# Rebalancing the odd mixer's depthwise convolution: more taps of the fourth channel tile on the TensorEngine, with the third head-pair iteration widened to match

A Trainium2 kernel in raw Bass, reviewed for correctness before it was run.

## The reference

~~~python
import math
import jax
import jax.numpy as jnp
from jax import lax
import numpy as np
D_MODEL = 1024
BATCH = 1
SEQ = 512
DEPTH = 2
N_ATTN_HEADS = 8
HEAD_DIM = 64
ATTN_WIDTH = N_ATTN_HEADS * HEAD_DIM
LRU_WIDTH = D_MODEL // 2
LRU_BLOCKS = 8
LRU_BLOCK = LRU_WIDTH // LRU_BLOCKS
LRU_CONV = 4
LRU_C = 8.0
CONV_WIDTH = D_MODEL // 2
CONV_KERNEL = 31
MOBA_BLOCK = 256
MOBA_TOPK = 3
MOBA_QCHUNK = 64
IDX_HEADS = 8
IDX_DIM = 64
DSA_TOPK_MAX = 256
DSA_QCHUNK = 128
REL_BUCKETS = 32
REL_MAX_EXACT = REL_BUCKETS // 2
REL_MAX_DIST = 128
D_FF = 2816
EPS = 1e-6
NEG = -1e30
EVEN_SPLITS = (LRU_WIDTH, LRU_WIDTH, ATTN_WIDTH, ATTN_WIDTH, ATTN_WIDTH)
ODD_SPLITS = (2 * CONV_WIDTH, ATTN_WIDTH, ATTN_WIDTH, ATTN_WIDTH, IDX_HEADS * IDX_DIM, IDX_DIM, IDX_HEADS)
kernel_name = 'hybrid_rglru_moba_conformer_dsa_macaron'
def _split(z, sizes):
    idx = list(np.cumsum(sizes)[:-1])
    return jnp.split(z, idx, axis=-1)
def rms_norm(x, g):
    xf = x.astype(jnp.float32)
    y = xf * lax.rsqrt(jnp.mean(xf * xf, axis=-1, keepdims=True) + EPS)
    return (y * g.astype(jnp.float32)).astype(x.dtype)
def layer_norm(x, g, b):
    xf = x.astype(jnp.float32)
    mu = jnp.mean(xf, axis=-1, keepdims=True)
    var = jnp.mean(jnp.square(xf - mu), axis=-1, keepdims=True)
    y = (xf - mu) * lax.rsqrt(var + EPS)
    return (y * g.astype(jnp.float32) + b.astype(jnp.float32)).astype(x.dtype)
def swiglu(x, w_gate, w_up, w_down):
    return (jax.nn.silu(x @ w_gate) * (x @ w_up)) @ w_down
def causal_depthwise_conv(x, w, b):
    width = w.shape[0]
    y = lax.conv_general_dilated(
        x, w[:, None, :].astype(x.dtype), window_strides=(1,), padding=[(width - 1, 0)],
        dimension_numbers=('NWC', 'WIO', 'NWC'), feature_group_count=x.shape[-1])
    return y + b.astype(x.dtype)
def rel_bucket(dist):
    n = jnp.maximum(dist, 0)
    nf = jnp.maximum(n, 1).astype(jnp.float32)
    large = REL_MAX_EXACT + (jnp.log(nf / REL_MAX_EXACT) / math.log(REL_MAX_DIST / REL_MAX_EXACT)
                             * (REL_BUCKETS - REL_MAX_EXACT)).astype(jnp.int32)
    large = jnp.minimum(large, REL_BUCKETS - 1)
    return jnp.where(n < REL_MAX_EXACT, n, large)
def head_rms(x, g):
    return rms_norm(x, g)
def _lru_combine(e1, e2):
    a1, b1 = e1
    a2, b2 = e2
    return a1 * a2, a2 * b1 + b2
def rg_lru(x, w_a, b_a, w_x, b_x, lam):
    bsz, seq, width = x.shape
    xb = x.reshape(bsz, seq, LRU_BLOCKS, LRU_BLOCK)
    r = jax.nn.sigmoid(jnp.einsum('bsgi,gij->bsgj', xb, w_a).reshape(bsz, seq, width) + b_a)
    i = jax.nn.sigmoid(jnp.einsum('bsgi,gij->bsgj', xb, w_x).reshape(bsz, seq, width) + b_x)
    log_a = -LRU_C * r.astype(jnp.float32) * jax.nn.softplus(-lam.astype(jnp.float32))
    a = jnp.exp(log_a)
    mult = jnp.sqrt(-jnp.expm1(2.0 * log_a))
    u = mult * (i * x).astype(jnp.float32)
    _, h = lax.associative_scan(_lru_combine, (a, u), axis=1)
    return h.astype(x.dtype)
def moba_attention(q, k, v, rel_bias):
    bsz, seq, nh, hd = q.shape
    nb = -(-seq // MOBA_BLOCK)
    pad = nb * MOBA_BLOCK - seq
    qh = q.transpose(0, 2, 1, 3)
    kh = jnp.pad(k.transpose(0, 2, 1, 3), ((0, 0), (0, 0), (0, pad), (0, 0)))
    vh = jnp.pad(v.transpose(0, 2, 1, 3), ((0, 0), (0, 0), (0, pad), (0, 0)))
    kblk = kh.reshape(bsz, nh, nb, MOBA_BLOCK, hd)
    vblk = vh.reshape(bsz, nh, nb, MOBA_BLOCK, hd)
    kmean = jnp.mean(kblk.astype(jnp.float32), axis=3).astype(k.dtype)
    topk = min(MOBA_TOPK, nb)
    scale = hd ** -0.5
    bidx = jnp.arange(bsz)[:, None, None, None]
    hidx = jnp.arange(nh)[None, :, None, None]
    h5 = jnp.arange(nh)[None, :, None, None, None]
    offs = jnp.arange(MOBA_BLOCK)
    blk_ids = jnp.arange(nb)
    def chunk(t0):
        qc = lax.dynamic_slice_in_dim(qh, t0, MOBA_QCHUNK, axis=2)
        t = t0 + jnp.arange(MOBA_QCHUNK)
        own = t0 // MOBA_BLOCK
        gate = jnp.einsum('bhcd,bhnd->bhcn', qc, kmean).astype(jnp.float32)
        gate = jnp.where(blk_ids < own, gate, NEG)
        _, sel = lax.top_k(gate, topk)
        valid = jnp.arange(topk) < own
        ksel = kblk[bidx, hidx, sel]
        vsel = vblk[bidx, hidx, sel]
        s_pos = sel[..., None] * MOBA_BLOCK + offs
        lsel = jnp.einsum('bhcd,bhcjsd->bhcjs', qc, ksel).astype(jnp.float32) * scale
        lsel = lsel + rel_bias[rel_bucket(t[None, None, :, None, None] - s_pos), h5].astype(jnp.float32)
        lsel = jnp.where(valid[:, None], lsel, NEG)
        kown = lax.dynamic_slice_in_dim(kh, own * MOBA_BLOCK, MOBA_BLOCK, axis=2)
        vown = lax.dynamic_slice_in_dim(vh, own * MOBA_BLOCK, MOBA_BLOCK, axis=2)
        s_own = own * MOBA_BLOCK + offs
        lown = jnp.einsum('bhcd,bhsd->bhcs', qc, kown).astype(jnp.float32) * scale
        lown = lown + rel_bias[rel_bucket(t[:, None] - s_own[None, :])].transpose(2, 0, 1).astype(jnp.float32)
        lown = jnp.where(s_own[None, :] <= t[:, None], lown, NEG)
        logits = jnp.concatenate([lsel.reshape(bsz, nh, MOBA_QCHUNK, topk * MOBA_BLOCK), lown], axis=-1)
        p = jax.nn.softmax(logits, axis=-1).astype(v.dtype)
        psel = p[..., :topk * MOBA_BLOCK].reshape(bsz, nh, MOBA_QCHUNK, topk, MOBA_BLOCK)
        pown = p[..., topk * MOBA_BLOCK:]
        return (jnp.einsum('bhcjs,bhcjsd->bhcd', psel, vsel)
                + jnp.einsum('bhcs,bhsd->bhcd', pown, vown))
    starts = jnp.arange(seq // MOBA_QCHUNK) * MOBA_QCHUNK
    outs = lax.map(chunk, starts)
    return outs.transpose(1, 0, 3, 2, 4).reshape(bsz, seq, nh * hd)
def dsa_attention(q, k, v, qi, ki, wi, rel_bias):
    bsz, seq, nh, hd = q.shape
    n_sel = min(DSA_TOPK_MAX, seq // 4)
    qchunk = min(DSA_QCHUNK, seq)
    scale = hd ** -0.5
    idx_scale = IDX_DIM ** -0.5 * IDX_HEADS ** -0.5
    bidx = jnp.arange(bsz)[:, None, None]
    key_pos = jnp.arange(seq)
    def chunk(t0):
        t = t0 + jnp.arange(qchunk)
        qic = lax.dynamic_slice_in_dim(qi, t0, qchunk, axis=1)
        wic = lax.dynamic_slice_in_dim(wi, t0, qchunk, axis=1)
        sc = jax.nn.relu(jnp.einsum('bchd,bsd->bchs', qic, ki).astype(jnp.float32))
        isc = jnp.einsum('bchs,bch->bcs', sc, wic.astype(jnp.float32)) * idx_scale
        isc = jnp.where(key_pos[None, None, :] <= t[None, :, None], isc, NEG)
        _, sel = lax.top_k(isc, n_sel)
        valid = sel <= t[None, :, None]
        ksel = k[bidx, sel]
        vsel = v[bidx, sel]
        qc = lax.dynamic_slice_in_dim(q, t0, qchunk, axis=1)
        logit = jnp.einsum('bchd,bckhd->bhck', qc, ksel).astype(jnp.float32) * scale
        bias = rel_bias[rel_bucket(t[None, :, None] - sel)].transpose(0, 3, 1, 2).astype(jnp.float32)
        logit = jnp.where(valid[:, None], logit + bias, NEG)
        p = jax.nn.softmax(logit, axis=-1).astype(v.dtype)
        return jnp.einsum('bhck,bckhd->bchd', p, vsel)
    starts = jnp.arange(seq // qchunk) * qchunk
    outs = lax.map(chunk, starts)
    return outs.transpose(1, 0, 2, 3, 4).reshape(bsz, seq, nh * hd)
def even_mixer(h, w_in, conv_w, conv_b, ra_w, ra_b, ix_w, ix_b, lam, q_norm, k_norm, w_out, rel_bias):
    bsz, seq, _ = h.shape
    gate, xr, q, k, v = _split(h @ w_in, EVEN_SPLITS)
    xr = causal_depthwise_conv(xr, conv_w, conv_b)
    ya = rg_lru(xr, ra_w, ra_b, ix_w, ix_b, lam) * jax.nn.gelu(gate)
    q = head_rms(q.reshape(bsz, seq, N_ATTN_HEADS, HEAD_DIM), q_norm)
    k = head_rms(k.reshape(bsz, seq, N_ATTN_HEADS, HEAD_DIM), k_norm)
    v = v.reshape(bsz, seq, N_ATTN_HEADS, HEAD_DIM)
    yb = moba_attention(q, k, v, rel_bias)
    return jnp.concatenate([ya, yb], axis=-1) @ w_out
def odd_mixer(h, w_in, dw_w, dw_b, ln_g, ln_b, q_norm, k_norm, w_out, rel_bias):
    bsz, seq, _ = h.shape
    glu, q, k, v, qi, ki, wi = _split(h @ w_in, ODD_SPLITS)
    ca, cg = jnp.split(glu, 2, axis=-1)
    c = ca * jax.nn.sigmoid(cg)
    c = causal_depthwise_conv(c, dw_w, dw_b)
    c = jax.nn.silu(layer_norm(c, ln_g, ln_b))
    q = head_rms(q.reshape(bsz, seq, N_ATTN_HEADS, HEAD_DIM), q_norm)
    k = head_rms(k.reshape(bsz, seq, N_ATTN_HEADS, HEAD_DIM), k_norm)
    v = v.reshape(bsz, seq, N_ATTN_HEADS, HEAD_DIM)
    qi = qi.reshape(bsz, seq, IDX_HEADS, IDX_DIM)
    yd = dsa_attention(q, k, v, qi, ki, wi, rel_bias)
    return jnp.concatenate([c, yd], axis=-1) @ w_out
def setup_inputs(seed: int = 0) -> dict:
    key = jax.random.key(seed)
    ks = iter(jax.random.split(key, 40))
    n_even = (DEPTH + 1) // 2
    n_odd = DEPTH // 2
    def nrm(shape, fan_in):
        return jax.random.normal(next(ks), shape, jnp.float32) * fan_in ** -0.5
    def gain(shape):
        return 1.0 + 0.02 * jax.random.normal(next(ks), shape, jnp.float32)
    def bias(shape):
        return 0.01 * jax.random.normal(next(ks), shape, jnp.float32)
    x = jax.random.normal(next(ks), (BATCH, SEQ, D_MODEL), jnp.float32)
    rel_bias = 0.2 * jax.random.normal(next(ks), (REL_BUCKETS, N_ATTN_HEADS), jnp.float32)
    ffn1_norm = gain((DEPTH, D_MODEL))
    ffn1_w_gate = nrm((DEPTH, D_MODEL, D_FF), D_MODEL)
    ffn1_w_up = nrm((DEPTH, D_MODEL, D_FF), D_MODEL)
    ffn1_w_down = nrm((DEPTH, D_FF, D_MODEL), D_FF)
    mix_norm = gain((DEPTH, D_MODEL))
    ffn2_norm = gain((DEPTH, D_MODEL))
    ffn2_w_gate = nrm((DEPTH, D_MODEL, D_FF), D_MODEL)
    ffn2_w_up = nrm((DEPTH, D_MODEL, D_FF), D_MODEL)
    ffn2_w_down = nrm((DEPTH, D_FF, D_MODEL), D_FF)
    ev_w_in = nrm((n_even, D_MODEL, sum(EVEN_SPLITS)), D_MODEL)
    ev_conv_w = nrm((n_even, LRU_CONV, LRU_WIDTH), LRU_CONV)
    ev_conv_b = bias((n_even, LRU_WIDTH))
    ev_ra_w = nrm((n_even, LRU_BLOCKS, LRU_BLOCK, LRU_BLOCK), LRU_BLOCK)
    ev_ra_b = bias((n_even, LRU_WIDTH))
    ev_ix_w = nrm((n_even, LRU_BLOCKS, LRU_BLOCK, LRU_BLOCK), LRU_BLOCK)
    ev_ix_b = bias((n_even, LRU_WIDTH))
    a0 = jax.random.uniform(next(ks), (n_even, LRU_WIDTH), jnp.float32, 0.9, 0.999)
    s = a0 ** (1.0 / LRU_C)
    ev_lambda = jnp.log(s) - jnp.log1p(-s)
    ev_q_norm = gain((n_even, HEAD_DIM))
    ev_k_norm = gain((n_even, HEAD_DIM))
    ev_w_out = nrm((n_even, LRU_WIDTH + ATTN_WIDTH, D_MODEL), LRU_WIDTH + ATTN_WIDTH)
    od_w_in = nrm((n_odd, D_MODEL, sum(ODD_SPLITS)), D_MODEL)
    od_dw_w = nrm((n_odd, CONV_KERNEL, CONV_WIDTH), CONV_KERNEL)
    od_dw_b = bias((n_odd, CONV_WIDTH))
    od_ln_g = gain((n_odd, CONV_WIDTH))
    od_ln_b = bias((n_odd, CONV_WIDTH))
    od_q_norm = gain((n_odd, HEAD_DIM))
    od_k_norm = gain((n_odd, HEAD_DIM))
    od_w_out = nrm((n_odd, CONV_WIDTH + ATTN_WIDTH, D_MODEL), CONV_WIDTH + ATTN_WIDTH)
    return {
        'x': x, 'rel_bias': rel_bias,
        'ffn1_norm': ffn1_norm, 'ffn1_w_gate': ffn1_w_gate, 'ffn1_w_up': ffn1_w_up, 'ffn1_w_down': ffn1_w_down,
        'mix_norm': mix_norm,
        'ffn2_norm': ffn2_norm, 'ffn2_w_gate': ffn2_w_gate, 'ffn2_w_up': ffn2_w_up, 'ffn2_w_down': ffn2_w_down,
        'ev_w_in': ev_w_in, 'ev_conv_w': ev_conv_w, 'ev_conv_b': ev_conv_b, 'ev_ra_w': ev_ra_w, 'ev_ra_b': ev_ra_b,
        'ev_ix_w': ev_ix_w, 'ev_ix_b': ev_ix_b, 'ev_lambda': ev_lambda, 'ev_q_norm': ev_q_norm,
        'ev_k_norm': ev_k_norm, 'ev_w_out': ev_w_out,
        'od_w_in': od_w_in, 'od_dw_w': od_dw_w, 'od_dw_b': od_dw_b, 'od_ln_g': od_ln_g, 'od_ln_b': od_ln_b,
        'od_q_norm': od_q_norm, 'od_k_norm': od_k_norm, 'od_w_out': od_w_out,
    }
def reference(x, rel_bias,
              ffn1_norm, ffn1_w_gate, ffn1_w_up, ffn1_w_down,
              mix_norm,
              ffn2_norm, ffn2_w_gate, ffn2_w_up, ffn2_w_down,
              ev_w_in, ev_conv_w, ev_conv_b, ev_ra_w, ev_ra_b, ev_ix_w, ev_ix_b, ev_lambda,
              ev_q_norm, ev_k_norm, ev_w_out,
              od_w_in, od_dw_w, od_dw_b, od_ln_g, od_ln_b, od_q_norm, od_k_norm, od_w_out):
    for i in range(DEPTH):
        h = rms_norm(x, ffn1_norm[i])
        x = x + 0.5 * swiglu(h, ffn1_w_gate[i], ffn1_w_up[i], ffn1_w_down[i])
        h = rms_norm(x, mix_norm[i])
        j = i // 2
        if i % 2 == 0:
            x = x + even_mixer(h, ev_w_in[j], ev_conv_w[j], ev_conv_b[j], ev_ra_w[j], ev_ra_b[j],
                               ev_ix_w[j], ev_ix_b[j], ev_lambda[j], ev_q_norm[j], ev_k_norm[j],
                               ev_w_out[j], rel_bias)
        else:
            x = x + odd_mixer(h, od_w_in[j], od_dw_w[j], od_dw_b[j], od_ln_g[j], od_ln_b[j],
                              od_q_norm[j], od_k_norm[j], od_w_out[j], rel_bias)
        h = rms_norm(x, ffn2_norm[i])
        x = x + 0.5 * swiglu(h, ffn2_w_gate[i], ffn2_w_up[i], ffn2_w_down[i])
    return x
_drawn_inputs = setup_inputs
def setup_inputs(seed=0):
    import zlib
    import numpy as np
    out = dict(_drawn_inputs(seed))
    spreads = {}
    factors = {'ffn1_norm': 3.775,
     'mix_norm': 3.387,
     'ffn2_norm': 4.449,
     'ev_ra_b': 8.0,
     'ev_ix_b': 8.0,
     'ev_q_norm': 8.0,
     'ev_k_norm': 8.0,
     'od_dw_b': 8.0,
     'od_ln_g': 6.632,
     'od_ln_b': 8.0,
     'od_q_norm': 8.0,
     'od_k_norm': 8.0}
    for name, (base, spread) in spreads.items():
        noise = np.random.default_rng([zlib.crc32(name.encode()), seed]).standard_normal(out[name].shape)
        drawn = base * np.exp(spread * noise) if base else spread * noise
        out[name] = jnp.asarray(drawn.astype(out[name].dtype))
    for name, factor in factors.items():
        out[name] = (out[name] * factor).astype(out[name].dtype)
    return out
~~~

## The kernel before

This version passed the check below.

Parts that the change does not touch are left out, as marked.

~~~python
from contextlib import ExitStack
import numpy as np
import concourse.bass as bass
from concourse import mybir
F32 = mybir.dt.float32
F32R = mybir.dt.float32r
ALU = mybir.AluOpType
ACT = mybir.ActivationFunctionType
AX_X = mybir.AxisListType.X
ds = bass.ds
P = 128
T = 512
TT = T // P
D = 1024
KT = D // P
DFF = 2816
FT = DFF // P
GROUPS = (8, 8, 6)
UNIT = KT * P
RAW = 4
EPS = 1e-6
NEG = -1e30
HEADS = 8
HD = 64
BUCKETS = 32
TAPS = 4
DW_TAPS = 31
TE_TAPS = (16, 24, 16, 16)
VE_TAPS = [DW_TAPS - n for n in TE_TAPS]
LRU_C = 8.0
GLU_FIRST = 2
ROWS_AFTER = {m: (0, 2, 0, 2) for m in range(2, 8)}
FIRST_ROW = {m: sum(sum(ROWS_AFTER[k]) for k in range(2, m)) for m in ROWS_AFTER}
IDX_TAPS = (3, 3, 3, 3, 3)
ROW_TAPS = {4: 2}
ROW_ROUNDS = {4: 3, 5: 4, 6: 4, 7: 5}
CONV_ROUNDS = (5, 5)
PAIR_ROUNDS = ((4, 3, 3, 3, 3, 1), (2, 2, 1, 0, 0))
PAIR_TAPS = ((1, 1, 0, 0, 0, 0), (2, 2, 2, 4, 4), (4, 4, 4, 4, 3))
TAP_ORDER = [*[(0, TE_TAPS[0] + k) for k in range(VE_TAPS[0])], (1, TE_TAPS[1]), (1, TE_TAPS[1] + 1), (2, TE_TAPS[2]), (3, TE_TAPS[3]),
             *[(1, TE_TAPS[1] + k) for k in range(2, VE_TAPS[1])], *[(j, TE_TAPS[j] + k) for j in (2, 3) for k in range(1, VE_TAPS[j])]]
SKEW = 640
FFN_UNITS = 2 * FT + len(GROUPS) * KT
EVEN_IN = 5
IDX_IN = 5
GLU_IN = 8
EARLY = {"even": (4, 5, 0, 1, 2, 6), "odd": (4, 5, 0, 1, 2, 3, 6)}
READY = {"even": 4, "odd": 2}
LATE = {"even": (3, 7), "odd": (7,)}
SPLIT_TILES = 4
X_AFTER = ((0, 1), (2, 3), (4, 5), (6,), (7,))
OUT_UNITS = KT + 1
CONV_UNITS = [n // KT for n in TE_TAPS]
ODD_IN = [3 + n for n in CONV_UNITS[1:]] + [3]
ODD_SLOTS = [max(5, n) for n in ODD_IN]
EVEN_UNITS = 4 * EVEN_IN + OUT_UNITS
ODD_FIRST = IDX_IN + GLU_IN + CONV_UNITS[0]
ODD_BASE = [ODD_FIRST + sum(ODD_IN[:i]) for i in range(5)]
ODD_UNITS = ODD_BASE[4] + OUT_UNITS
PHASES = ("ffn", "even", "ffn", "ffn", "odd", "ffn")
PHASE_UNITS = {"ffn": FFN_UNITS, "even": EVEN_UNITS, "odd": ODD_UNITS}
UNIT_BASE = [sum(PHASE_UNITS[p] for p in PHASES[:i]) for i in range(len(PHASES) + 1)]
NUNITS = UNIT_BASE[-1]
ODD_START = UNIT_BASE[PHASES.index("odd")]
ODD_END = ODD_START + ODD_UNITS
ODD_RAW = 3
ODD_SLOT = (1, 2, 0)
def in_odd(n):
    return type(n) is int and ODD_START <= n < ODD_END
def odd_before(slot):
    return sum(m % RAW == slot for m in range(ODD_START, ODD_END))
X_UPDATES = {"ffn": len(GROUPS) * KT, "even": 0, "odd": 0}
X_BASE = [sum(X_UPDATES[p] for p in PHASES[:i]) for i in range(len(PHASES) + 1)]
LATE_BASE = [sum(SPLIT_TILES - 1 for p in PHASES[:i] if p in LATE) for i in range(len(PHASES) + 1)]
FFN_BASE = [FT * PHASES[:i].count("ffn") for i in range(len(PHASES) + 1)]
VEC_SIZES = (("norm", len(PHASES) * KT), ("conv_w", 4 * TAPS), ("conv_b", 4), ("ra_b", 4), ("ix_b", 4),
             ("lam", 4), ("ev_q", 1), ("ev_k", 1), ("dw_w", 4 * DW_TAPS), ("dw_b", 4), ("ln_g", 4),
             ("ln_b", 4), ("od_q", 1), ("od_k", 1))
COL = {}
NVEC = 0
for _name, _n in VEC_SIZES:
    COL[_name] = NVEC
    NVEC += _n
def build(nc, xt_in, w_stream, vec_in, bd_in, relb_in, onehot_in, ident_in, out):
    with ExitStack() as ctx:
        top = [(nc.sbuf_base + 31) // 32 * 32]
        def sb(name, shape, dt=F32, at=None):
            size = int(np.prod(shape[1:])) * 4
            if at is None:
                at, top[0] = top[0], top[0] + (size + 31) // 32 * 32
            return nc.alloc_sbuf_tensor_at(name, shape, dt, offset=at)
        def sem(name):
            return ctx.enter_context(nc.semaphore(name))
        xt = sb("xt", [P, KT * T])
# ... lines 95 to 168 left out
        skew = nc.dram_tensor("skew", [HEADS, P, SKEW], F32).ap()
        ps_s = ctx.enter_context(nc.psum_tensor("ps_s", [P, 2, T], F32))
        ps_t = ctx.enter_context(nc.psum_tensor("ps_t", [P, 2, T], F32))
        ps_unit = ctx.enter_context(nc.psum_tensor("ps_unit", [P, 2, T], F32))
        ps_misc = ctx.enter_context(nc.psum_tensor("ps_misc", [P, T], F32))
        ps_y = ctx.enter_context(nc.psum_tensor("ps_y", [P, T], F32))
# ... lines 175 to 266 left out
        relu_done = sem("relu_done")
        isc_done = sem("isc_done")
        top_done = sem("top_done")
        cut_done = sem("cut_done")
        sel_done = sem("sel_done")
        qi_hi_done = sem("qi_hi_done")
        qi_lo_done = sem("qi_lo_done")
        glu_sig_done = sem("glu_sig_done")
        glu_done = sem("glu_done")
        dw_done = sem("dw_done")
        c_hi_done = sem("c_hi_done")
        c_lo_done = sem("c_lo_done")
        mean_mm = sem("mean_mm")
        ln_add_done = sem("ln_add_done")
        cen_done = sem("cen_done")
        cen_sq_done = sem("cen_sq_done")
        var_mm = sem("var_mm")
        ln_std_done = sem("ln_std_done")
        ln_rcol_done = sem("ln_rcol_done")
        ln_diag_done = sem("ln_diag_done")
        ln_bc_done = sem("ln_bc_done")
        ln_inv_done = sem("ln_inv_done")
        scaled_done = sem("scaled_done")
        cy_done = sem("cy_done")
        ln_chain = sem("ln_chain")
        gq_done = sem("gq_done")
        causal_done = sem("causal_done")
        table_loaded = sem("table_loaded")
        stored = sem("stored")
        block = ctx.enter_context(nc.Block())
        def odd_lo(n):
            return (w_lo_3rd[:, :], w_lo[:, 1, :], w_lo[:, 0, :])[(n - ODD_START) % ODD_RAW]
        def on_dve(a, r):
            return a >= 4 and r > 1
        def turned_at(h, t):
            return 7 * h + (3, 4, 0, 3)[t]
        def scores_read(a, r):
            rows = [(b, q) for b in range(a + 1) for q in range(8) if (b, q) <= (a, r) and on_dve(b, q) == on_dve(a, r)]
            return masked_done if on_dve(a, r) else scaled_q_done, len(rows)
        def xt_tile(d):
            return xt[:, ds(d * T, T)]
        def out_base(i):
            return UNIT_BASE[i + 1] - OUT_UNITS
        ps_norm = ps_unit[:, out_base(PHASES.index("odd")) % 2, :] if "odd" in PHASES else None
        def late(i, d, of_late, of_unit):
            if d < SPLIT_TILES - 1:
                return of_late, LATE_BASE[i] + d + 1
            return of_unit, out_base(i) + d + 2
        def late_bank(i, d):
            if d < SPLIT_TILES:
                return (ps_s, ps_t)[d // 2][:, d % 2, :]
            return ps_unit[:, (out_base(i) + d + 1) % 2, :]
        def gate_bank(j, which):
            return ps_misc[:, :] if (j, which) == (3, 1) else ps_y[:, :]
        def pair_step(it, u):
            return u if ODD_SLOTS[it] == 5 or u < 4 else 9 - u
        def gain(col, d):
            return vec[:, ds(COL[col] + d, 1)]
        @block.sync
        def _(sp):
            def load(n, slot):
                sp.dma_start(raw[:, slot, :], w_stream[ds(n, 1), :, :].rearrange("a p c -> (a p) c")).then_inc(w_landed[slot], 16)
            load(0, 0)
            for d in range(1, KT):
                sp.dma_start(xt_tile(d), xt_in[d]).then_inc(x_landed[d], 16)
                if d == 3:
                    load(1, 1)
            for n in range(2, RAW):
                load(n, n)
            sp.dma_start(ident[:, :], ident_in).then_inc(c_landed, 16)
            sp.dma_start(relb, relb_in).then_inc(c_landed, 16)
            sp.dma_start(onehot, onehot_in).then_inc(c_landed, 16)
            sp.dma_start(bd_raw, bd_in).then_inc(c_landed, 16)
            def odd_used(n):
                k = n - ODD_START
                sp.wait_ge(w_hi_done, n + 1)
                sp.wait_ge(lo_landed[k % ODD_RAW], 16 * (k // ODD_RAW + 1))
            def odd_load(n):
                k, slot = n - ODD_START, ODD_SLOT[(n - ODD_START) % ODD_RAW]
                if k < ODD_RAW:
                    sp.wait_ge(w_lo_done, max(m for m in range(ODD_START) if m % RAW == slot) + 1)
                else:
                    odd_used(n - ODD_RAW)
                sp.dma_start(raw[:, slot, :], w_stream[n]).then_inc(odd_landed[k % ODD_RAW], 16)
            with sp.Fori(1, ODD_START // RAW) as i:
                for s in range(RAW):
                    sp.wait_ge(w_lo_done, i * RAW + (s - RAW + 1))
                    load(i * RAW + s, s)
            for n in range(ODD_START // RAW * RAW, ODD_START):
                sp.wait_ge(w_lo_done, n - RAW + 1)
                load(n, n % RAW)
            for n in range(ODD_START, ODD_END):
                odd_load(n)
            for n in range(ODD_END, ODD_END + RAW):
                users = [m for m in range(ODD_START, ODD_END) if ODD_SLOT[(m - ODD_START) % ODD_RAW] == n % RAW]
                if users:
                    odd_used(users[-1])
                else:
                    sp.wait_ge(unit_done, max(m for m in range(ODD_START, ODD_END) if (m - ODD_START) % ODD_RAW == 0) + 1)
                load(n, n % RAW)
            after = -(-(ODD_END + RAW) // RAW)
            for n in range(ODD_END + RAW, after * RAW):
                sp.wait_ge(w_lo_done, n - RAW + 1 - ODD_UNITS)
                load(n, n % RAW)
            with sp.Fori(after, NUNITS // RAW) as i:
                for s in range(RAW):
                    sp.wait_ge(w_lo_done, i * RAW + (s - RAW + 1 - ODD_UNITS))
                    load(i * RAW + s, s)
            for n in range(NUNITS // RAW * RAW, NUNITS):
                sp.wait_ge(w_lo_done, n - RAW + 1 - ODD_UNITS)
                load(n, n % RAW)
# ... lines 378 to 442 left out
        def _(pe):
# ... lines 444 to 550 left out
            def turn(a, r):
                R = 8 * a + r
# ... lines 553 to 646 left out
            def even(i):
                n0 = UNIT_BASE[i]
                for it in range(4):
                    for u in range(5):
# ... lines 651 to 653 left out
                        elif it and u == 1:
# ... lines 655 to 657 left out
                            blocks(n % 2, range(KT // 2, KT), of_x(1), of_x(0)).then_inc(unit_done, 1)
                        elif it or u > 1:
                            x_unit(n, n % 2)
                        if it:
                            if u == 1:
                                lru_gate(it - 1, 1)
                            attend(it - 1, u, it == 1)
                        if u == 2:
                            head_ssq(it)
                        if u == 3:
                            turn_v(it, n0 + 5 * it + 2)
                        if u == 4:
                            spread_k(it)
                mix_out(i, 3)
            def index_row(q):
                t, h = 1 + q // HEADS, q % HEADS
                n = (t + 1) * P
                if q == 0:
                    pe.wait_ge(qi_lo_done, 4)
                    pe.wait_ge(ki_landed, 32)
                if q >= 2:
                    pe.wait_ge(relu_done, min(q - q % 2, HEADS * 3))
                else:
                    pe.wait_ge(scaled_q_done, 32)
                f = slice(h % 2 * HD, h % 2 * HD + HD)
                qi = slice((4 + h // 2) * T + t * P, (4 + h // 2) * T + (t + 1) * P)
                product(ps_s[:, q % 2, 0:n], a_hi[f, qi], a_lo[f, qi], ki_hi[f, 0:n], ki_lo[f, 0:n],
                        True, True).then_inc(idx_done, 1)
            def odd(i):
                n0 = UNIT_BASE[i]
                first_units(i)
                for u in range(IDX_IN):
                    n = n0 + GLU_FIRST + u
                    x_unit(n, n % 2)
                    if u == 2:
                        pe.wait_ge(unit_read, n0 + GLU_FIRST + 1)
                        pe.wait_ge(rstd_done, i + 1)
                        for t in range(TT):
                            mm = pe.transpose(ps_misc[:, t * P:(t + 1) * P], t0[:, t * P:(t + 1) * P], ident[:, :])
                        mm.then_inc(wi_turned, 1)
                for m in range(GLU_FIRST, GLU_IN):
                    n, q = n0 + IDX_IN + m, FIRST_ROW[m]
                    start_unit(n)
                    for part, rows in enumerate(ROWS_AFTER[m]):
                        mm = blocks(n % 2, (2 * part, 2 * part + 1), of_x(1), of_x(0))
                        if part == 3:
                            mm.then_inc(unit_done, 1)
                        for _ in range(rows):
                            index_row(q)
                            q += 1
                for c in range(CONV_UNITS[0]):
                    conv_unit(0, c, n0 + IDX_IN + GLU_IN + c)
                for it in range(4):
                    for u in range(ODD_SLOTS[it]):
                        n = n0 + ODD_BASE[it] + u
                        if u < 3:
                            x_unit(n, n % 2)
                        elif u < ODD_IN[it]:
                            conv_unit(it + 1, u - 3, n)
                        if it == 3 and u == 3:
                            pe.wait_ge(ln_std_done, 1)
                        if it:
                            attend(4 + it - 1, u, it == 1)
                        if it == 3:
                            conv_norm(u)
                        if u == 2:
                            head_ssq(4 + it)
                        if u == 3:
                            turn_v(4 + it, n0 + ODD_BASE[it] + 2)
                        if pair_step(it, u) == 4:
                            spread_k(4 + it)
                mix_out(i, 7)
            def conv_unit(j, c, n):
                start_unit(n)
                if c == 0:
                    pe.wait_ge(c_lo_done, j + 1)
                at = j % 2 * 2 * T + KT * c
                blocks(n % 2, range(KT), lambda k: a_hi[:, at + k:at + k + T], lambda k: a_lo[:, at + k:at + k + T]
                       ).then_inc(unit_done, 1)
            def conv_norm(u):
                if u == 0:
                    pe.wait_ge(ln_add_done, 1)
                    pe.wait_ge(kn_done, 7)
                    pe.matmul(ps_misc[:, :], ones[:, :], branch_sum, start=True, stop=True).then_inc(mean_mm, 1)
                if u == 2:
                    pe.wait_ge(ln_add_done, 2)
                    pe.wait_ge(y_lo_done, 6)
                    for t in range(TT):
                        mm = pe.matmul(ps_y[:, t:t + 1], branch_sum[:, t * P:(t + 1) * P], ones[:, 0:1], start=True, stop=True)
                    mm.then_inc(var_mm, 1)
                    pe.wait_ge(cen_done, 4)
                if u == 3:
                    pe.wait_ge(ln_diag_done, 1)
                    pe.wait_ge(unit_read, out_base(PHASES.index("odd")) - 1)
                    pe.matmul(ps_norm, ones[:, :], branch_diag, start=True, stop=True).then_inc(ln_bc_done, 1)
            for i, phase in enumerate(PHASES):
                {"ffn": ffn, "even": even, "odd": odd}[phase](i)
        @block.scalar
        def _(act):
            def minus_hi(n):
                k = n - ODD_START
                act.wait_ge(odd_landed[k % ODD_RAW], 16 * (k // ODD_RAW + 1))
                act.wait_ge(unit_done, n - 2)
                act.activation(odd_lo(n), raw[:, ODD_SLOT[k % ODD_RAW], :], ACT.Copy, scale=-1.0).then_inc(minus_hi_done, 1)
            def odd_hi(n):
                if n == ODD_START:
                    minus_hi(n)
                act.wait_ge(unit_done, n - 1)
                act.activation(w_hi[:, n % 2, :], raw[:, ODD_SLOT[(n - ODD_START) % ODD_RAW], :], ACT.Copy).then_inc(w_hi_done, 1)
                if n + 1 < ODD_END:
                    minus_hi(n + 1)
            after_odd = [False]
            def split_hi(n, slot, s, is_first=False):
                if in_odd(n):
                    odd_hi(n)
                    return
                if type(n) is int and n >= ODD_END:
# ... lines 775 to 967 left out
            def mix_out(i, a):
# ... lines 969 to 981 left out
                for d in range(KT):
                    if d == 0 or d >= SPLIT_TILES:
                        m = n + 3 + max(d, SPLIT_TILES - 1)
                        split_hi(m, m % RAW, m % 2)
# ... lines 986 to 998 left out
                            norm_std(i)
                        if it:
                            attend(it - 1, u, it == 1)
                        pair_in(it, u, n)
                        if it == 0 and u == 2:
                            load_table(ACT.Exp)
                        lru(it - 1, u)
                mix_out(i, 3)
            def index_row(q):
                n = (2 + q // HEADS) * P
                act.wait_ge(idx_done, q + 1)
                if q >= 2:
                    act.wait_ge(isc_done, q - 1)
                act.activation(relu[q % 2][:, 0:n], ps_s[:, q % 2, 0:n], ACT.Relu).then_inc(relu_done, 1)
            def odd(i):
                n0 = UNIT_BASE[i]
                for m in range(GLU_FIRST):
                    n = n0 + m
                    split_hi(n + 2, (n + 2) % RAW, (n + 2) % 2)
                    if m == 0:
                        norm_std(i)
                glu_gate(1, n0 + 1)
                for u in range(IDX_IN):
                    n = n0 + GLU_FIRST + u
                    split_hi(n + 2, (n + 2) % RAW, (n + 2) % 2)
                    if u == 0:
                        conv_high(0)
                        act.wait_ge(unit_read, n + 1)
                        act.activation(ki_hi[0:HD, :], t0[0:HD, :], ACT.Copy).then_inc(ki_hi_done, 1)
                        act.wait_ge(ki_lo_done, 1)
                        act.dma_start(ki_hi[HD:P, :].bitcast(F32), ki_hi[0:HD, :].bitcast(F32)).then_inc(ki_landed, 16)
                        act.dma_start(ki_lo[HD:P, :].bitcast(F32), ki_lo[0:HD, :].bitcast(F32)).then_inc(ki_landed, 16)
                    else:
                        act.wait_ge(unit_read, n + 1)
                        act.activation(a_hi[:, (3 + u) * T:(4 + u) * T], t1[:, :], ACT.Copy).then_inc(qi_hi_done, 1)
                for m in range(GLU_FIRST, GLU_IN):
                    n = n0 + IDX_IN + m
                    for q in range(FIRST_ROW[m], FIRST_ROW[m] + sum(ROWS_AFTER[m])):
                        index_row(q)
                    split_hi(n + 2, (n + 2) % RAW, (n + 2) % 2)
                    if m % 2:
                        glu_gate(m, n)
                    if m == 4:
                        conv_high(1)
                for n in range(n0 + IDX_IN + GLU_IN, n0 + ODD_FIRST):
                    split_hi(n + 2, (n + 2) % RAW, (n + 2) % 2)
                for it in range(4):
                    for u in range(ODD_SLOTS[it]):
                        n = n0 + ODD_BASE[it] + u
                        if u < ODD_IN[it]:
                            split_hi(n + 2, (n + 2) % RAW, (n + 2) % 2)
                        if u == 1 and it in (1, 2):
                            conv_high(it + 1)
                        if it == 3 and u == 1:
                            conv_norm(u)
                        if it:
                            attend(4 + it - 1, u, it == 1)
                        if it == 3 and u == 4:
                            load_table(ACT.Silu)
                        pair_in(4 + it, pair_step(it, u), n)
                        if it == 3 and u > 1:
                            conv_norm(u)
                        if u == 2:
                            load_table(ACT.Exp)
                mix_out(i, 7)
            def glu_gate(m, n):
                act.wait_ge(unit_read, n + 1)
                act.activation(t2[:, :], t2[:, :], ACT.Sigmoid).then_inc(glu_sig_done, 1)
            def conv_high(j):
                act.wait_ge(glu_done, j + 1)
                if j < 2:
                    act.wait_ge(pad_done, 5)
                at = j % 2 * 2 * T
                act.activation(a_hi[:, at:at + T + DW_TAPS - 1], c_pad[j], ACT.Copy).then_inc(c_hi_done, 1)
            def conv_norm(u):
                if u == 1:
                    for c in range(4):
                        act.wait_ge(cen_done, c + 1)
                        act.activation(squares[c], cv[c], ACT.Square).then_inc(cen_sq_done, 1)
                if u == 2:
                    act.wait_ge(var_mm, 1)
                    act.activation(small[:, 1:1 + TT], ps_y[:, 0:TT], ACT.Sqrt, bias=small[:, 0:1], scale=1.0 / (4 * P)).then_inc(ln_std_done, 1)
                if u == 3:
                    act.wait_ge(ln_bc_done, 1)
                    act.activation(branch_inv, ps_norm, ACT.Copy).then_inc(ln_inv_done, 1)
                if u == 4:
                    for c in range(5):
                        if c < 4:
                            act.wait_ge(scaled_done, c + 1)
                            act.activation(cv[c], cv[c], ACT.Silu, bias=gain("ln_b", c)).then_inc(cy_done, 1)
                        if c:
                            act.wait_ge(cy_done, c)
                            act.activation(a_hi[:, (c - 1) * T:c * T], cv[c - 1], ACT.Copy).then_inc(l_hi_done, 1)
            act.dma_start(vec[:, :], vec_in).then_inc(vec_landed, 16)
            act.dma_start(xt_tile(0), xt_in[0]).then_inc(x_landed[0], 16)
            act.wait_ge(vec_landed, 16)
            for d in range(KT):
                if d < 2:
                    split_hi(d, d, d, is_first=True)
                act.wait_ge(x_landed[d], 16)
                split_x(0, d)
            act.activation(sp[:, 0:4], vec[:, COL["lam"]:COL["lam"] + 4], ACT.Abs).then_inc(spe_done, 1)
            act.wait_ge(spe_done, 1)
            act.activation(sp[:, 4:8], sp[:, 0:4], ACT.Exp, scale=-1.0).then_inc(spe_done, 1)
            act.wait_ge(const_done, 10)
            act.wait_ge(c_landed, 16 * 4)
            for i, phase in enumerate(PHASES):
                {"ffn": ffn, "even": even, "odd": odd}[phase](i)
        @block.vector
        def _(dve):
            def split_lo(n, slot, s):
# ... lines 1110 to 1145 left out
            def gate(n, s, tile):
                dve.wait_ge(unit_done, n + 1)
                if type(tile) is not int or tile > 0:
                    dve.wait_ge(silu_done, tile)
                dve.tensor_tensor(t0[:, :], ps_unit[:, s, :], rstd[:, :], ALU.mult).then_inc(unit_read, 1)
            def up(n, s, tile):
                dve.wait_ge(unit_done, n + 1)
                dve.wait_ge(silu_done, tile + 1)
                if type(tile) is not int or tile > 0:
                    dve.wait_ge(a_hi_done, tile)
                dve.tensor_tensor(t2[:, :], ps_unit[:, s, :], t1[:, :], ALU.mult).then_inc(unit_read, 1)
# ... lines 1157 to 1160 left out
            def pair(n, j, tile, n0, norm=None):
                for m in range(2):
# ... lines 1163 to 1167 left out
                    gate(n + 2 * m, (n0 + 2 * m) % 2, tile + m)
                    if norm is None or m == 1:
                        lo_ahead(n + (2 * m + 2), 2 * m + 2, n0)
                    up(n + (2 * m + 1), (n0 + 2 * m + 1) % 2, tile + m)
                    lo_ahead(n + (2 * m + 3), 2 * m + 3, n0)
                    hidden_lo(j + m, tile + m)
            def add_down(n, s, d, x_count):
                dve.wait_ge(unit_done, n + 1)
                if type(x_count) is not int or x_count > 0:
                    dve.wait_ge(x_added, x_count)
                dve.tensor_tensor(t0[:, :], ps_unit[:, s, :], half[:, :], ALU.mult).then_inc(unit_read, 1)
# ... lines 1179 to 1417 left out
            def even(i):
# ... lines 1419 to 1422 left out
                for it in range(4):
                    for u in range(5):
# ... lines 1425 to 1433 left out
                        if u == 4 and it < 3:
                            gate_in(it, n)
                        if (it or u) and (it, u) != (3, 4):
                            split_lo(n + 2, (n + 2) % RAW, (n + 2) % 2)
                        if it:
# ... lines 1439 to 1475 left out
            def tap():
# ... lines 1477 to 1479 left out
                src, w = c_pad[j][:, k:k + T], gain("dw_w", DW_TAPS * j + k)
                if k == TE_TAPS[j]:
                    dve.wait_ge(glu_done, j + 1)
                    dve.tensor_scalar(cv[j], src, w, gain("dw_b", j), ALU.mult, ALU.add).then_inc(dw_done, 1)
# ... lines 1484 to 1538 left out
            def odd(i):
# ... lines 1540 to 1568 left out
                        dve.wait_ge(ki_hi_done, 1)
                        dve.tensor_tensor(ki_lo[0:HD, :], t0[0:HD, :], ki_hi[0:HD, :].bitcast(F32), ALU.subtract).then_inc(ki_lo_done, 1)
                    for _ in range(IDX_TAPS[u]):
                        tap()
                dve.wait_ge(wi_turned, 1)
                w = ps_misc[:, :].rearrange("p (t f) -> p t f", f=P)[:, :, HD:HD + HEADS]
                dve.tensor_scalar(wi.rearrange("p (t h) -> p t h", h=HEADS), w, (HD ** -0.5) * (HEADS ** -0.5), None,
                                  ALU.mult).then_inc(wi_done, 1)
                dve.wait_ge(wi_done, 1)
                rounds = 0
                for m in range(GLU_FIRST, GLU_IN):
                    n, rows = n0 + IDX_IN + m, sum(ROWS_AFTER[m])
                    taps_left, rounds_left = ROW_TAPS.get(m, 0), ROW_ROUNDS.get(m, 0)
                    for q in range(FIRST_ROW[m], FIRST_ROW[m] + rows):
                        index_row(q)
                        if taps_left:
                            tap()
                            taps_left -= 1
                        elif rounds_left:
                            cut_round(rounds)
                            rounds, rounds_left = rounds + 1, rounds_left - 1
                    for _ in range(taps_left):
                        tap()
                    glu_in(m, n)
                    split_lo(n + 2, (n + 2) % RAW, (n + 2) % 2)
                    if m % 2:
                        glu(m)
                    if m == 4:
                        conv_low(1)
                    for _ in range(rounds_left):
                        cut_round(rounds)
                        rounds += 1
                for k, n in enumerate(range(n0 + IDX_IN + GLU_IN, n0 + ODD_FIRST)):
                    conv_add(0, k, n)
                    split_lo(n + 2, (n + 2) % RAW, (n + 2) % 2)
                    for _ in range(CONV_ROUNDS[k]):
                        cut_round(rounds)
                        rounds += 1
                for it in range(4):
                    for u in range(ODD_SLOTS[it]):
                        n = n0 + ODD_BASE[it] + u
                        if it == 0 and u == 0:
                            dve.wait_ge(glu_done, 4)
                        if u < 3:
                            pair_read(4 + it, u, n)
                        elif u < ODD_IN[it]:
                            conv_add(it + 1, u - 3, n)
                        if u < ODD_IN[it]:
                            split_lo(n + 2, (n + 2) % RAW, (n + 2) % 2)
                        if it == 0 and u < 5:
                            for _ in range(PAIR_ROUNDS[0][u]):
                                cut_round(rounds)
                                rounds += 1
                        if it == 3 and u == 1:
                            conv_norm(u)
                        if it:
                            attend(4 + it - 1, u, it == 1)
                        if u == 1 and it in (1, 2):
                            conv_low(it + 1)
                        pair_in(4 + it, pair_step(it, u))
                        if it:
                            attend_end(4 + it - 1, u)
                        if it == 3 and u in (1, 2):
                            conv_norm(u + 1)
                        if (it == 0 and u == 5) or it == 1:
                            for _ in range(PAIR_ROUNDS[it][u]):
                                cut_round(rounds)
                                rounds += 1
                        if it < 3:
                            for _ in range(PAIR_TAPS[it][u]):
                                tap()
                        if it == 2 and u == 4:
                            dve.wait_ge(unit_read, n + 1)
                            conv_norm(0)
                        if it == 3 and u == 3:
                            conv_norm(4)
                mix_out(i, 7)
            dve.wait_ge(const_done, 10)
            dve.wait_ge(vec_landed, 16)
            for d in range(KT):
                if d < 2:
                    split_lo(d, d, d)
                dve.wait_ge(x_landed[d], 16)
                split_x(0, d)
            dve.wait_ge(sp_done, 1)
            dve.reciprocal(sp[:, 8:12], sp[:, 12:16]).then_inc(sp_inv_done, 1)
            for i, phase in enumerate(PHASES):
                {"ffn": ffn, "even": even, "odd": odd}[phase](i)
def columns(w, start, tiles):
    part = w[:, start:start + tiles * P]
    return part.reshape(KT, P, tiles, P).transpose(2, 1, 0, 3).reshape(tiles, P, UNIT)
def ffn_units(w_gate, w_up, w_down):
    gate_up = np.stack([columns(w_gate, 0, FT), columns(w_up, 0, FT)], 1).reshape(2 * FT, P, UNIT)
    down = w_down.reshape(FT, P, KT, P).transpose(2, 1, 0, 3)
    parts, f = [], 0
    for tiles in GROUPS:
        parts.append(gate_up[2 * f:2 * (f + tiles)])
        group = np.zeros((KT, P, UNIT), np.float32)
        group[:, :, :tiles * P] = down[:, :, f:f + tiles].reshape(KT, P, tiles * P)
        parts.append(group)
        f += tiles
    return parts
def out_units(w, phase):
    ks = list(EARLY[phase] + LATE[phase])
    blocks = columns(w, 0, KT).reshape(KT, P, KT, P)[:, :, ks]
    first = np.zeros((SPLIT_TILES + 1, P, KT, P), np.float32)
    n = len(EARLY[phase])
    first[:SPLIT_TILES, :, :n] = blocks[:SPLIT_TILES, :, :n]
    for d in range(SPLIT_TILES):
        first[-1, :, d * (KT - n):(d + 1) * (KT - n)] = blocks[d, :, n:]
    return [first.reshape(SPLIT_TILES + 1, P, UNIT), blocks[SPLIT_TILES:].reshape(-1, P, UNIT)]
def tap_units(w, i):
    units = np.zeros((CONV_UNITS[i], P, KT, P), np.float32)
    for k in range(TE_TAPS[i]):
        units[k // KT, np.arange(P), k % KT, np.arange(P)] = w[k, i * P:(i + 1) * P]
    return [units.reshape(CONV_UNITS[i], P, UNIT)]
def by_tile(v):
    return v.reshape(-1, P).T
def lay_out(a):
    even, odd = a["ev_w_in"][0], a["od_w_in"][0]
    pair = lambda w, starts, i: [columns(w, s + i * P, 1) for s in starts]
    units = []
    units += ffn_units(a["ffn1_w_gate"][0], a["ffn1_w_up"][0], a["ffn1_w_down"][0])
    for i in range(4):
        units += pair(even, (1024, 1536, 2048, 512, 0), i)
    units += out_units(a["ev_w_out"][0], "even")
    units += ffn_units(a["ffn2_w_gate"][0], a["ffn2_w_up"][0], a["ffn2_w_down"][0])
# ... lines 1696 to 1738 left out
def kernel(**inputs):
# ... lines 1740 to 1743 left out
    args = [nc.dram_tensor(k + "_dram", v.shape, mybir.dt.from_np(v.dtype), kind="ExternalInput").ap() for k, v in arrays.items()]
    out = nc.dram_tensor("out_dram", (KT, P, T), F32, kind="ExternalOutput").ap()
# ... lines 1746 to 1749 left out
~~~

## The change

The change moves eight taps of the last channel tile of the 31-tap convolution from VectorE to TensorE, as diagonal weight units with a hi/lo split. This adds one weight unit, and the third head-pair iteration grows from five slots to six. The remaining VectorE taps are spread again over the slots. Attention stays in the first five slots, and the layer-norm sum starts after the last convolution unit has been added.

~~~diff
--- before.py
+++ after.py
@@ -24,9 +24,9 @@
 HD = 64
 BUCKETS = 32
 TAPS = 4
 DW_TAPS = 31
-TE_TAPS = (16, 24, 16, 16)
+TE_TAPS = (16, 24, 16, 24)
 VE_TAPS = [DW_TAPS - n for n in TE_TAPS]
 LRU_C = 8.0
 GLU_FIRST = 2
 ROWS_AFTER = {m: (0, 2, 0, 2) for m in range(2, 8)}
@@ -35,9 +35,9 @@
 ROW_TAPS = {4: 2}
 ROW_ROUNDS = {4: 3, 5: 4, 6: 4, 7: 5}
 CONV_ROUNDS = (5, 5)
 PAIR_ROUNDS = ((4, 3, 3, 3, 3, 1), (2, 2, 1, 0, 0))
-PAIR_TAPS = ((1, 1, 0, 0, 0, 0), (2, 2, 2, 4, 4), (4, 4, 4, 4, 3))
+PAIR_TAPS = ((1, 1, 0, 0, 0, 0), (1, 1, 2, 3, 4), (3, 3, 3, 3, 2, 0))
 TAP_ORDER = [*[(0, TE_TAPS[0] + k) for k in range(VE_TAPS[0])], (1, TE_TAPS[1]), (1, TE_TAPS[1] + 1), (2, TE_TAPS[2]), (3, TE_TAPS[3]),
              *[(1, TE_TAPS[1] + k) for k in range(2, VE_TAPS[1])], *[(j, TE_TAPS[j] + k) for j in (2, 3) for k in range(1, VE_TAPS[j])]]
 SKEW = 640
 FFN_UNITS = 2 * FT + len(GROUPS) * KT
@@ -318,9 +318,9 @@
             return ps_unit[:, (out_base(i) + d + 1) % 2, :]
         def gate_bank(j, which):
             return ps_misc[:, :] if (j, which) == (3, 1) else ps_y[:, :]
         def pair_step(it, u):
-            return u if ODD_SLOTS[it] == 5 or u < 4 else 9 - u
+            return u if it or u < 4 else 9 - u
         def gain(col, d):
             return vec[:, ds(COL[col] + d, 1)]
         @block.sync
         def _(sp):
@@ -715,9 +715,9 @@
                         elif u < ODD_IN[it]:
                             conv_unit(it + 1, u - 3, n)
                         if it == 3 and u == 3:
                             pe.wait_ge(ln_std_done, 1)
-                        if it:
+                        if it and u < 5:
                             attend(4 + it - 1, u, it == 1)
                         if it == 3:
                             conv_norm(u)
                         if u == 2:
@@ -1050,9 +1050,9 @@
                         if u == 1 and it in (1, 2):
                             conv_high(it + 1)
                         if it == 3 and u == 1:
                             conv_norm(u)
-                        if it:
+                        if it and u < 5:
                             attend(4 + it - 1, u, it == 1)
                         if it == 3 and u == 4:
                             load_table(ACT.Silu)
                         pair_in(4 + it, pair_step(it, u), n)
@@ -1620,9 +1620,9 @@
                                 cut_round(rounds)
                                 rounds += 1
                         if it == 3 and u == 1:
                             conv_norm(u)
-                        if it:
+                        if it and u < 5:
                             attend(4 + it - 1, u, it == 1)
                         if u == 1 and it in (1, 2):
                             conv_low(it + 1)
                         pair_in(4 + it, pair_step(it, u))
@@ -1636,9 +1636,9 @@
                                 rounds += 1
                         if it < 3:
                             for _ in range(PAIR_TAPS[it][u]):
                                 tap()
-                        if it == 2 and u == 4:
+                        if it == 2 and u == ODD_SLOTS[2] - 1:
                             dve.wait_ge(unit_read, n + 1)
                             conv_norm(0)
                         if it == 3 and u == 3:
                             conv_norm(4)
~~~

## The check

The check is the build for the chip, then a run in the instruction-level simulator with its race detector on. The run must end, and the outputs must be finite and agree with the reference within bounds. The ways it can end:

A. it passes
B. a data race: two accesses to the same memory (SBUF, PSUM or DRAM) that nothing orders, a PSUM bank conflict among them
C. a semaphore race: a wait that different increments can meet, or an increment or clear that is not ordered with a wait and can change what the wait sees
D. deadlock or hang: instructions wait on each other for ever, whether the build finds the cycle, the simulator stops, or the run times out
E. NaN or inf turns up in an output or on the way
F. wrong values: finite, but they differ from the reference by more than the check allows
G. a read of memory that was never written or still holds another tile's data, or an access out of bounds
H. the build refuses the kernel: no space, an operand or instruction that the hardware rules do not allow, or a check of the builder such as low-precision accumulation
I. the chip stops the program with an error

## The review, before the run

**Derived constants.** `CONV_UNITS` goes from [2,3,2,2] to [2,3,2,3], `ODD_IN` to [6,5,6,3] and `ODD_SLOTS` to [6,5,6,5]. `ODD_UNITS` goes from 43 to 44, `ODD_END` from 276 to 277 and `NUNITS` from 344 to 345.

**Taps.** `VE_TAPS` sums to 44. The calls are 15 in the index slots, 2 in the rows, then 2 + 11 + 14, which is also 44. Tap (3,24) opens `cv[3]` at it=0, u=1, long before `conv_add(3, 0)`. The last taps run at it=2, u=4. `conv_norm(0)` runs at u=5, after `dve.wait_ge(unit_read, n + 1)` for the third add. Safe as far as shown.

**Shapes.** `conv_unit(3, 2)` reads columns up to 2T+23+T. `conv_high(3)` fills T+30 columns from 2T. `tap_units` fills three units from 24 taps. Safe.

**Slots.** `pair_step` keeps the 4/5 swap for it=0 only; it=2 gives 4, then 5. Step 5 was already passed to `pair_in` at it=0. `PAIR_TAPS[2]` has six entries. `attend` is guarded by `u < 5` on PE, ACT and DVE. `attend_end(4 + it - 1, u)` is not guarded and now sees u=5. Its body is not shown, so this is a small risk.

**PSUM.** `ps_norm` moves to bank 268 % 2 = 0, last used by unit 266. PE waits for `unit_read` ≥ `out_base` − 1 = 267, which covers it. The last FFN now starts at an odd unit, as the FFNs at 97 and 165 already do.

**Raw ring at the exit.**
- Unit 277 takes slot 1, whose last odd user is 275. `odd_used` covers it.
- Unit 278 takes slot 2, last user 276, also covered.
- Unit 279 takes slot 3 and waits for `unit_done` ≥ 276.
- Unit 280 takes slot 0, last user 274, covered.
- `after` is 71, so 281 to 283 run in the plain loop, which was empty before. For 281 it waits for `w_lo_done` ≥ 234, which is the lo split of 277. Correct.
- `odd_before` is 11 for every slot. The first wait for 277 should be 70 − 11 = 59 loads, and 58 + 1 exist.

**Low-weight buffers at the exit.** This place deserves the least trust. Inside the odd phase, `odd_lo` rotates `(w_lo_3rd, w_lo[:, 1, :], w_lo[:, 0, :])` by `(n - ODD_START) % ODD_RAW`. Outside it, a unit uses `w_lo[:, n % 2, :]`.

Before the change the last odd unit was k=42 (n=275), in `w_lo_3rd`. Unit 276 then took `w_lo[0]`, last read by 274. Unit 277 took `w_lo[1]`, last read by 273. The usual two-unit distance covered both.

Now the last odd unit is k=43 (n=276), and 43 % 3 = 1 puts its low half in `w_lo[:, 1, :]`. Unit 277 is odd, so its split also writes `w_lo[:, 1, :]`. The distance is one unit, not two.

The steady-state order for a new split is that unit n−2 is done, as in `act.wait_ge(unit_done, n - 1)` in `odd_hi`. For 277 that gives `unit_done` ≥ 276, which proves only that 275 has finished. In `mix_out` on ACT, 277 is split at d=6, just as PE starts unit 276. If DVE follows the same schedule, it overwrites the low weights that PE is still loading. The engines are independent (the Trainium skill, "Trainium Architecture — The Big Picture"), so only a semaphore can order this pair.

A wait for `unit_done` ≥ 277 in `split_lo` would close it. That body is left out and the change adds no such wait. The old count did not need one.

**Numerics.** Tile 1 already runs 24 taps this way, so wrong values are unlikely except as a consequence of the overwrite. No uninitialised read was found. No wait cycle was found: load 279 waits for unit 275, which does not depend on it.

Chances: A 34%, B 49%, C 2%, D 6%, E 1%, F 4%, G 2%, H 2%, I 0%.

Forecast: B

## The result

The version failed with a data race.

~~~text
RaceCondition: Single-core race (core 0)
WRITE(w_lo_55) without proper synchronization with prior op READ(w_lo_55) which is PE instruction #7335, but this WRITE is only synchronized with PE instructions through #7332.
Prior Instruction I-6303 :  PE Matmult out=[dt.float32@ps_unit_set:[[1024, 128], [1, 512]]] in=[dt.float32r@a_hi_56_set+2048:[[4096, 128], [1, 512]], dt.float32r@w_lo_55_set+1024:[[2048, 128], [1, 128]]] start_tensor_calc=False stop_tensor_calc=False tile_size=(128, 128) tile_position=(0, 0) 
Current Instruction I-13172 : DVE TensorTensor wait:S[w_hi_done]>=278 out=[dt.float32r@w_lo_55_set+1024:[[2048, 128], [1, 1024]]] in=[dt.float32@raw_52_set+1024:[[4096, 128], [1, 1024]], dt.float32@w_hi_54_set+1024:[[2048, 128], [1, 1024]]] op=AluOpType.subtract  update:S[w_lo_done]++1
~~~

## Why

**The fault.** The lines that cause it are `TE_TAPS = (16, 24, 16, 24)`, through `ODD_UNITS`, and two rules that choose the buffer for a unit's low weights.

- Inside the odd phase, `odd_lo` rotates over `(w_lo_3rd[:, :], w_lo[:, 1, :], w_lo[:, 0, :])` by `(n - ODD_START) % ODD_RAW`.
- Outside it, unit n uses half `n % 2` of `w_lo`, as the calls `split_lo(n + 2, (n + 2) % RAW, (n + 2) % 2)` pass it.

**The arithmetic.** `FFN_UNITS` is 68 and `EVEN_UNITS` is 29, so `ODD_START` is 233.

- Before, `ODD_UNITS` was 43. The last odd unit, 275, has k = 42 and sat in `w_lo_3rd`. Unit 276 took half 0, last read by 274 (k = 41). Unit 277 took half 1, last read by 273 (k = 40).
- After, `ODD_UNITS` is 44 and `ODD_END` is 277. The last odd unit, 276, has k = 43, and 43 % 3 = 1 gives half 1. Unit 277 is odd and also gives half 1. Neighbouring units now share one low buffer.

**The message fits these two units.**

- The write waits for `S[w_hi_done]>=278`, which is n + 1 for n = 277. It reads `raw` at 1024, slot 277 % 4 = 1, and writes `w_lo` at 1024, half 1.
- The read puts its result in `ps_unit` at 0, which is bank 276 % 2 = 0. Its weights are the first 128 columns of half 1, and its moving operand is `a_hi` at 2048, tile 4.
- Tile 4 is the first entry of `EARLY["odd"]`, and `out_units` lays the last output unit in that order. Unit 276 is the last of nine output units (268 to 276), so the read is in its first block.

The write is ordered with PE through #7332 and the read is #7335. This is what an order reaching to the end of unit 275 would look like, but the lines that number PE's instructions are left out.

**Repair.** None is shown. The smallest one supported here makes the low split of the first unit after the odd phase wait for unit 276, before its subtract (not run):

`if type(n) is int and n == ODD_END: dve.wait_ge(unit_done, ODD_END)`

`unit_done` is raised by the last matmul of a unit, so 277 means that every read of unit 276's low weights is over. That orders the pair itself and does not merely quiet the check.

It must stand after DVE has done everything that unit 276 needs, such as emptying bank 0 of unit 274. Otherwise PE and DVE would wait on each other. The lines that would show this are left out.

Unit 278 needs nothing. It takes half 0, last read by 274.

Swapping the two halves inside `odd_lo` is not a free alternative. Unit 234 would then write half 0, which unit 232 reads, while `act.wait_ge(unit_done, n - 2)` proves only that 231 is done. Returning `TE_TAPS[3]` to 16, with the slot and tap tables that go with it, gives back the version that passed.

**Not involved.** The `PAIR_TAPS` rows, `pair_step`, the `u < 5` guards and the `conv_norm(0)` position choose no low-weight buffer.

**Not settled.** The run stopped at this race, so nothing shows whether another fault lies behind it, in `attend_end` at u = 5 for example. It is also not shown what wait for the next units the left-out part of `split_lo` holds.

## On a chip

It can do harm: if VectorE reaches the subtract while TensorE is still loading unit 276's low weights, part of output tile 7 of the odd mixer is computed with unit 277's low parts. The Trainium skill ("Trainium Architecture — The Big Picture") says the engines run independently and that unsynchronised access to the same memory is a real hazard. How often the timing would allow it, and whether an error in the low parts would exceed the bound, nothing shown settles.

## The review in hindsight

The review named the fault and the letter. The deciding step was to set the two buffer rules side by side at the phase's last unit: "Now the last odd unit is k=43 (n=276), and 43 % 3 = 1 puts its low half in `w_lo[:, 1, :]`. Unit 277 is odd, so its split also writes `w_lo[:, 1, :]`."

It then compared the distance with what the usual wait proves, and found that `unit_done` ≥ 276 reaches only to unit 275. The tool's two operands, half 1 of `w_lo` and bank 0 of `ps_unit`, agree with that pair.

Working the old count through the same rule was equally useful. It showed why the earlier version needed no wait beyond the usual two-unit one here: 275 lay in `w_lo_3rd`, so 276 and 277 each found a half two or more units old.

## What to carry to other kernels

When a change alters the number of units in a phase, recompute which buffer the last unit of the phase and the first units after it use, especially where the phase rotates over three buffers and its neighbours over two. A wait that proves "two units back is done" is enough only while no two neighbouring units share a buffer. Check the entry and the exit of the phase separately, because an order of the rotation that suits one may break the other.
